# Sub-layer-norm sum of squares moved from the Vector engine to the Scalar engine inside the differential-attention loop, and the last adaLN product rescheduled

A Trainium2 kernel in raw Bass, reviewed for correctness before it was run.

## The reference

~~~python
import math
import jax, jax.numpy as jnp
from jax import lax
import numpy as np
D_MODEL = 1024
BATCH = 1
SEQ = 256
DEPTH = 2
N_MIXERS = 2
N_DIFF = (DEPTH + 1) // 2
N_RET = DEPTH // 2
DA_HEADS = 8
DA_HEAD_DIM = 64
DA_V_DIM = 2 * DA_HEAD_DIM
Q_BLOCK = 128
RET_HEADS = 4
RET_DK = 256
RET_DV = 512
RET_CHUNK = 128
N_EXPERTS = 64
TOP_K = 8
N_GROUPS = 8
TOPK_GROUPS = 4
EXPERT_FF = 256
SHARED_FF = 256
ROUTED_SCALE = 2.5
DISPATCH_BLOCK = 128
EPS = 1e-6
kernel_name = "hybrid_diffattn_retnet_moe_adaln"
def rmsnorm(x, g):
    xf = x.astype(jnp.float32)
    y = xf * lax.rsqrt(jnp.mean(xf * xf, axis=-1, keepdims=True) + EPS)
    return (y * g.astype(jnp.float32)).astype(x.dtype)
def alibi_slopes(n_heads):
    return 2.0 ** (-8.0 * jnp.arange(1, n_heads + 1, dtype=jnp.float32) / n_heads)
def diff_attention(xn, w_in, w_out, lq1, lk1, lq2, lk2, subln_g, layer_idx):
    B, S, _ = xn.shape
    H, dh, dv = DA_HEADS, DA_HEAD_DIM, DA_V_DIM
    proj = xn @ w_in
    q, k, v = jnp.split(proj, [2 * H * dh, 4 * H * dh], axis=-1)
    q = q.reshape(B, S, 2 * H, dh).transpose(0, 2, 1, 3) * (dh ** -0.5)
    k = k.reshape(B, S, 2 * H, dh).transpose(0, 2, 1, 3)
    v = v.reshape(B, S, H, dv).transpose(0, 2, 1, 3)
    lam_init = 0.8 - 0.6 * math.exp(-0.3 * layer_idx)
    lam = (jnp.exp(jnp.sum(lq1.astype(jnp.float32) * lk1.astype(jnp.float32)))
           - jnp.exp(jnp.sum(lq2.astype(jnp.float32) * lk2.astype(jnp.float32))) + lam_init)
    slopes2 = jnp.repeat(alibi_slopes(H), 2)
    n_blk = S // Q_BLOCK
    q_blocks = q.reshape(B, 2 * H, n_blk, Q_BLOCK, dh).transpose(2, 0, 1, 3, 4)
    kpos = jnp.arange(S)
    def one_block(args):
        qb, b_idx = args
        qpos = b_idx * Q_BLOCK + jnp.arange(Q_BLOCK)
        dist = (qpos[:, None] - kpos[None, :]).astype(jnp.float32)
        s = jnp.einsum('bhqd,bhkd->bhqk', qb, k).astype(jnp.float32) - slopes2[:, None, None] * dist
        s = jnp.where(dist >= 0, s, -jnp.inf)
        p = jax.nn.softmax(s, axis=-1).reshape(B, H, 2, Q_BLOCK, S)
        a = p[:, :, 0] - lam * p[:, :, 1]
        return jnp.einsum('bhqk,bhkv->bhqv', a.astype(v.dtype), v)
    o = lax.map(one_block, (q_blocks, jnp.arange(n_blk)))
    o = o.transpose(1, 0, 3, 2, 4).reshape(B, S, H, dv)
    o = rmsnorm(o, subln_g) * (1.0 - lam_init)
    return o.reshape(B, S, H * dv) @ w_out
def retention(xn, w_in, w_out, gn_g):
    B, S, _ = xn.shape
    H, dk, dv, C = RET_HEADS, RET_DK, RET_DV, RET_CHUNK
    n_c = S // C
    proj = (xn @ w_in).astype(jnp.float32)
    q, k, v, g = jnp.split(proj, [H * dk, 2 * H * dk, 2 * H * dk + H * dv], axis=-1)
    q = q.reshape(B, n_c, C, H, dk).transpose(1, 0, 3, 2, 4)
    k = k.reshape(B, n_c, C, H, dk).transpose(1, 0, 3, 2, 4) * (dk ** -0.5)
    v = v.reshape(B, n_c, C, H, dv).transpose(1, 0, 3, 2, 4)
    log_g = jnp.log1p(-(2.0 ** (-5.0 - jnp.arange(H, dtype=jnp.float32))))
    idx = jnp.arange(C, dtype=jnp.float32)
    diff = idx[:, None] - idx[None, :]
    decay = jnp.where(diff >= 0, jnp.exp(log_g[:, None, None] * jnp.maximum(diff, 0.0)), 0.0)
    zeta = jnp.exp(log_g[:, None] * (C - 1 - idx))
    xi = jnp.exp(log_g[:, None] * (idx + 1))
    g_c = jnp.exp(log_g * C)
    def step(R, inp):
        qc, kc, vc = inp
        inner = jnp.einsum('bhid,bhjd->bhij', qc, kc) * decay
        o = (jnp.einsum('bhij,bhjv->bhiv', inner, vc)
             + jnp.einsum('bhid,bhdv->bhiv', qc, R) * xi[:, :, None])
        R = g_c[:, None, None] * R + jnp.einsum('bhjd,bhjv->bhdv', kc * zeta[:, :, None], vc)
        return R, o
    R0 = jnp.zeros((B, H, dk, dv), jnp.float32)
    _, o = lax.scan(step, R0, (q, k, v))
    o = o.transpose(1, 0, 3, 2, 4).reshape(B, S, H, dv)
    o = rmsnorm(o, gn_g.reshape(H, dv))
    y = jax.nn.silu(g) * o.reshape(B, S, H * dv)
    return y.astype(xn.dtype) @ w_out
def moe(xm, router_w, router_b, w1, w3, w2, s_w1, s_w3, s_w2):
    B, S, D = xm.shape
    T = B * S
    E, K, BLK = N_EXPERTS, TOP_K, DISPATCH_BLOCK
    xt = xm.reshape(T, D)
    scores = jax.nn.sigmoid((xt @ router_w).astype(jnp.float32))
    choice = scores + router_b.astype(jnp.float32)
    grp = choice.reshape(T, N_GROUPS, E // N_GROUPS)
    grp_score = lax.top_k(grp, 2)[0].sum(-1)
    _, grp_idx = lax.top_k(grp_score, TOPK_GROUPS)
    grp_mask = jax.nn.one_hot(grp_idx, N_GROUPS, dtype=jnp.float32).sum(1) > 0
    choice = jnp.where(jnp.repeat(grp_mask, E // N_GROUPS, axis=1), choice, -jnp.inf)
    _, top_idx = lax.top_k(choice, K)
    top_w = jnp.take_along_axis(scores, top_idx, axis=1)
    top_w = top_w / jnp.sum(top_w, axis=-1, keepdims=True) * ROUTED_SCALE
    A = T * K
    flat_e = top_idx.reshape(A).astype(jnp.int32)
    flat_tok = jnp.arange(A, dtype=jnp.int32) // K
    flat_w = top_w.reshape(A)
    order = jnp.argsort(flat_e)
    e_s, tok_s, w_s = flat_e[order], flat_tok[order], flat_w[order]
    counts = jnp.bincount(flat_e, length=E).astype(jnp.int32)
    starts = jnp.cumsum(counts) - counts
    pad_counts = (counts + BLK - 1) // BLK * BLK
    pad_ends = jnp.cumsum(pad_counts)
    pad_starts = pad_ends - pad_counts
    dest = pad_starts[e_s] + jnp.arange(A, dtype=jnp.int32) - starts[e_s]
    n_blocks = -(-A // BLK) + E
    P = n_blocks * BLK
    buf_tok = jnp.full((P,), T, jnp.int32).at[dest].set(tok_s)
    buf_w = jnp.zeros((P,), jnp.float32).at[dest].set(w_s)
    blk_e = jnp.minimum(jnp.searchsorted(pad_ends, jnp.arange(n_blocks, dtype=jnp.int32) * BLK,
                                         side='right'), E - 1)
    x_pad = jnp.concatenate([xt, jnp.zeros((1, D), xt.dtype)], axis=0)
    def blk_step(acc, inp):
        tok, wgt, e = inp
        xb = x_pad[tok]
        h = jax.nn.silu(xb @ w1[e]) * (xb @ w3[e])
        yb = (h @ w2[e]) * wgt[:, None].astype(xb.dtype)
        return acc.at[tok].add(yb), None
    acc0 = jnp.zeros((T + 1, D), xt.dtype)
    acc, _ = lax.scan(blk_step, acc0,
                      (buf_tok.reshape(n_blocks, BLK), buf_w.reshape(n_blocks, BLK), blk_e))
    shared = (jax.nn.silu(xt @ s_w1) * (xt @ s_w3)) @ s_w2
    return (acc[:T] + shared).reshape(B, S, D)
def setup_inputs(seed: int = 0) -> dict:
    key = jax.random.key(seed)
    ks = jax.random.split(key, 25)
    D, F, SF, E = D_MODEL, EXPERT_FF, SHARED_FF, N_EXPERTS
    nrm = lambda k, shape, s: jax.random.normal(k, shape, jnp.float32) * s
    gain = lambda k, shape: 1.0 + 0.02 * jax.random.normal(k, shape, jnp.float32)
    ret_in = 2 * RET_HEADS * RET_DK + 2 * RET_HEADS * RET_DV
    return {
        "x": nrm(ks[0], (BATCH, SEQ, D), 1.0),
        "c": nrm(ks[1], (BATCH, D), 1.0),
        "norm_mix": gain(ks[2], (DEPTH, D)),
        "norm_ffn": gain(ks[3], (DEPTH, D)),
        "ada_w": nrm(ks[4], (DEPTH, D, 6 * D), 0.5 * D ** -0.5),
        "ada_b": nrm(ks[5], (DEPTH, 6 * D), 0.02),
        "da_w_in": nrm(ks[6], (N_DIFF, D, 6 * DA_HEADS * DA_HEAD_DIM), D ** -0.5),
        "da_w_out": nrm(ks[7], (N_DIFF, DA_HEADS * DA_V_DIM, D), (DA_HEADS * DA_V_DIM) ** -0.5),
        "da_lq1": nrm(ks[8], (N_DIFF, DA_HEAD_DIM), 0.1),
        "da_lk1": nrm(ks[9], (N_DIFF, DA_HEAD_DIM), 0.1),
        "da_lq2": nrm(ks[10], (N_DIFF, DA_HEAD_DIM), 0.1),
        "da_lk2": nrm(ks[11], (N_DIFF, DA_HEAD_DIM), 0.1),
        "da_subln": gain(ks[12], (N_DIFF, DA_V_DIM)),
        "ret_w_in": nrm(ks[13], (N_RET, D, ret_in), D ** -0.5),
        "ret_w_out": nrm(ks[14], (N_RET, RET_HEADS * RET_DV, D), (RET_HEADS * RET_DV) ** -0.5),
        "ret_gn": gain(ks[15], (N_RET, RET_HEADS * RET_DV)),
        "router_w": nrm(ks[16], (DEPTH, D, E), D ** -0.5),
        "router_b": nrm(ks[17], (DEPTH, E), 0.01),
        "exp_w1": nrm(ks[18], (DEPTH, E, D, F), D ** -0.5),
        "exp_w3": nrm(ks[19], (DEPTH, E, D, F), D ** -0.5),
        "exp_w2": nrm(ks[20], (DEPTH, E, F, D), F ** -0.5),
        "sh_w1": nrm(ks[21], (DEPTH, D, SF), D ** -0.5),
        "sh_w3": nrm(ks[22], (DEPTH, D, SF), D ** -0.5),
        "sh_w2": nrm(ks[23], (DEPTH, SF, D), SF ** -0.5),
        "final_norm": gain(ks[24], (D,)),
    }
def reference(x, c, norm_mix, norm_ffn, ada_w, ada_b, da_w_in, da_w_out, da_lq1, da_lk1,
              da_lq2, da_lk2, da_subln, ret_w_in, ret_w_out, ret_gn, router_w, router_b,
              exp_w1, exp_w3, exp_w2, sh_w1, sh_w3, sh_w2, final_norm):
    for i in range(DEPTH):
        mod = jax.nn.silu(c) @ ada_w[i] + ada_b[i]
        sh_a, sc_a, g_a, sh_f, sc_f, g_f = jnp.split(mod[:, None, :], 6, axis=-1)
        h = rmsnorm(x, norm_mix[i]) * (1.0 + sc_a) + sh_a
        j = i // N_MIXERS
        if i % N_MIXERS == 0:
            y = diff_attention(h, da_w_in[j], da_w_out[j], da_lq1[j], da_lk1[j],
                               da_lq2[j], da_lk2[j], da_subln[j], i)
        else:
            y = retention(h, ret_w_in[j], ret_w_out[j], ret_gn[j])
        x = x + g_a * y
        h = rmsnorm(x, norm_ffn[i]) * (1.0 + sc_f) + sh_f
        x = x + g_f * moe(h, router_w[i], router_b[i], exp_w1[i], exp_w3[i], exp_w2[i],
                          sh_w1[i], sh_w3[i], sh_w2[i])
    return rmsnorm(x, final_norm)
_drawn_inputs = setup_inputs
def setup_inputs(seed=0):
    import zlib
    import numpy as np
    out = dict(_drawn_inputs(seed))
    spreads = {}
    factors = {'da_lk1': 4.382, 'da_lq2': 4.776, 'ret_gn': 6.727, 'final_norm': 2.847}
    for name, (base, spread) in spreads.items():
        noise = np.random.default_rng([zlib.crc32(name.encode()), seed]).standard_normal(out[name].shape)
        drawn = base * np.exp(spread * noise) if base else spread * noise
        out[name] = __import__('jax').numpy.asarray(drawn.astype(out[name].dtype))
    for name, factor in factors.items():
        out[name] = (out[name] * factor).astype(out[name].dtype)
    return out
~~~

## The kernel before

This version passed the check below.

Parts that the change does not touch are left out, as marked.

~~~python
import math
from contextlib import ExitStack
import concourse.bass as bass
from concourse import mybir
F32 = mybir.dt.float32
BF16 = mybir.dt.bfloat16
F32R = mybir.dt.float32r
I32 = mybir.dt.int32
ALU = mybir.AluOpType
ACT = mybir.ActivationFunctionType
AX_X = mybir.AxisListType.X
P = 128
EPS = 1e-6
RING = 12
TW = 2048
SLOTS = 64
DA_HEADS, DA_DH = 8, 64
RET_HEADS, RET_DK = 4, 256
GROUPS, TOPG, TOPK = 8, 4, 8
ROUTED_SCALE = 2.5
FAR = 1e30
LATER = [(1, s) for s in range(4)] + [(0, s) for s in range(2, 6)] + [(1, 4), (1, 5)]
AT_PROJ = [2, 5, 8, 11]
AT_ITEM = [1, 3, 6, 9, 11, 14]
def plan_stream():
    later = [[("ada", l, 4 * s + q) for q in range(4)] for l, s in LATER]
    order = [("ada", 0, i) for i in range(8)]
    for i in range(12):
        order.append(("mix_in", 0, i))
        if i in AT_PROJ:
            order += later[AT_PROJ.index(i)]
    order += sum(later[4:], [])
    order += [("mix_out", 0, i) for i in range(4)]
    order += [("shared", 0, i) for i in range(3)] + [("pad",)] * 2
    moe = {0: len(order)}
    order += [("expert", 0, i) for i in range(192)]
    order += [("mix_in", 1, i) for i in range(24)] + [("mix_out", 1, i) for i in range(8)]
    order += [("shared", 1, i) for i in range(3)] + [("pad",)]
    moe[1] = len(order)
    order += [("expert", 1, i) for i in range(192)]
    return order, moe
def trunk(nc, x, c, norm_mix, norm_ffn, ada_w, ada_b, da_w_in, da_w_out, da_lq1, da_lk1, da_lq2, da_lk2,
          da_subln, ret_w_in, ret_w_out, ret_gn, router_w, router_b, exp_w1, exp_w3, exp_w2,
          sh_w1, sh_w3, sh_w2, final_norm, out):
    _, T, D = x.shape
    TC, KD = T // P, D // P
    E = router_w.shape[2]
    PAIRS = E // 2
    NH = D // 512
    LAM_INIT = 0.8 - 0.6 * math.exp(-0.3 * 0)
    DEPTH = 2
    DA_ITEMS = 2 * DA_HEADS
    order, MOE0 = plan_stream()
    where = {key: n for n, key in enumerate(order) if key[0] != "pad"}
    loads = [sum(1 for m in range(n % RING, n + 1, RING) if order[m][0] != "pad") for n in range(len(order))]
    assert all(MOE0[l] % 3 == 0 for l in range(DEPTH))
    with ExitStack() as ctx:
        def sb(name, shape, dt=F32):
            return ctx.enter_context(nc.sbuf_tensor(name, shape, dt))
        def sb2(name, width):
            with nc.sbuf_tensor(name + "_r", [P, width], F32R) as as_f32r:
                pass
            return sb(name, [P, width]), as_f32r
        def sem(name):
            return ctx.enter_context(nc.semaphore(name))
        ring, ring_r = zip(*(sb2(f"ring{i}", 3 * TW) for i in range(RING // 3)))
        X = sb("X", [P, TC, D])
        HH, HH_r = sb2("HH", 2 * TC * D)
        h = HH[:, 0:TC * D].rearrange("p (c d) -> p c d", c=TC)
        hT_hi = HH_r[:, TC * D:].rearrange("p (k t) -> p k t", k=KD)
        mods, mods_r = sb2("mods", 6 * D)
# ... lines 72 to 94 left out
        rb = sb("rb", [P, DEPTH, E])
        soft = sb("soft", [P, 3, 2 * DA_HEADS, 2])
        decay = sb("decay", [P, RET_HEADS, T])
        ret_s = sb("ret_s", [P, T + P])
        ss = sb("ss", [P, 16])
        rs = sb("rs", [P, 16])
        banks = [ctx.enter_context(nc.psum_tensor(f"bank{i}", [P, 512], F32)) for i in range(8)]
        mod_dram = nc.dram_tensor("mod_dram", [DEPTH, 6, D], F32, kind="Internal").ap()
        mrow0 = arena[:, 6144:6656].rearrange("p (s n) -> p s n", s=2)
        brow0 = arena[:, 6912:7424].rearrange("p (s n) -> p s n", s=2)
        nrow0 = arena[:, 7424:7680].rearrange("p (s n) -> p s n", s=1)
        mrow = HH[:, 0:2560].rearrange("p (s n) -> p s n", s=10)
        browA = HH[:, 2560:3584].rearrange("p (s n) -> p s n", s=4)
        nrowA = HH[:, 3584:3840].rearrange("p (s n) -> p s n", s=1)
        browB = arena[:, 8192:9728].rearrange("p (s n) -> p s n", s=6)
        nrowB = arena[:, 9728:10240].rearrange("p (s n) -> p s n", s=2)
# ... lines 111 to 114 left out
        da_v = arena[:, 4096:6144].rearrange("p (c d) -> p c d", c=TC)
        da_o = arena[:, 6144:8192].rearrange("p (c h d) -> p c h d", c=TC, h=DA_HEADS)
        da_oT = arena_r[:, 0:2048]
        da_s = arena[:, 10240:11264].rearrange("p (b m k) -> p b m k", b=2, m=2)
        da_a = arena[:, 11264:11776].rearrange("p (b k) -> p b k", b=2)
        da_aT = arena[:, 11776:12288].rearrange("p (b k q) -> p b k q", b=2, k=2)
        ret_v = arena[:, 4096:8192].rearrange("p (c d) -> p c d", c=TC)
        ret_sg = arena[:, 8192:12288].rearrange("p (c t) -> p c t", c=16)
        ret_yT = arena_r[:, 0:4096]
        ret_o = HH[:, :].rearrange("p (c h d) -> p c h d", c=TC, h=RET_HEADS)
        oT_full_at = {0: arena[:, 2048:4096], 1: arena[:, 4096:8192]}
        oT_lo = {0: arena_r[:, 2048:4096], 1: arena_r[:, 4096:8192]}
        high = {("mix_in", 0): (arena_r[:, 10240:12288], arena_r[:, 6144:8192]),
                ("mix_in", 1): (mods_r[:, 3 * D:5 * D], HH_r[:, 0:2 * D]),
                ("mix_out", 0): (arena_r[:, 4096:6144], arena_r[:, 10240:12288]),
                ("mix_out", 1): (mods_r[:, 3 * D:5 * D], arena_r[:, 8192:10240]),
                ("shared", 0): (arena_r[:, 10240:12288], arena_r[:, 3072:5120]),
                ("shared", 1): (arena_r[:, 10240:12288], arena_r[:, 3072:5120])}
        rw_hi = arena_r[:, 8192:9216].rearrange("p (k m) -> p k m", k=KD)
        rw_lo = arena_r[:, 9216:10240].rearrange("p (k m) -> p k m", k=KD)
        da_sq = arena[:, 2048:4096].rearrange("p (c h d) -> p c h d", c=TC, h=DA_HEADS)
        ret_junk = cb.rearrange("p k m -> p (k m)").bitcast(BF16)
        parts = arena[:, 0:3072].bitcast(BF16).rearrange("p (c r d) -> p c r d", c=TC, r=3)
        xg = arena[:, 8736:9760].rearrange("p (k n) -> p k n", k=KD)
        y = arena_r[:, 3072:5120].rearrange("p (r d) -> p r d", r=2)
        S = arena_r[:, 5120:5376]
        Pg = arena[:, 5376:5504].bitcast(BF16).rearrange("p (c n) -> p c n", c=TC)
        sg = arena[:, 5760:6272]
        eh = arena[:, 6272:6528].rearrange("p (b n) -> p b n", b=2)
        ehT = arena[:, 6528:6784].rearrange("p (b n) -> p b n", b=2)
        marks = arena[:, 10210:10212]
        wparts = arena[:, 9760:9952].bitcast(BF16).rearrange("p (c e r) -> p c e r", c=TC, r=3)
        wrest = arena[:, 9952:10080].rearrange("p (c e) -> p c e", c=TC)
        scoreT = arena[:, 6784:7040]
        w_slot = arena[:, 10208:10209]
        shT = arena[:, 6784:7296].rearrange("p (b t) -> p b t", b=2)
        score = arena[:, 7296:7424].rearrange("p (c e) -> p c e", c=TC)
        choice = arena[:, 7424:7552].rearrange("p (c e) -> p c e", c=TC)
        masked = arena[:, 7552:7680].rearrange("p (c e) -> p c e", c=TC)
# ... lines 154 to 176 left out
        c_silu, cb_ready = sem("c_silu"), sem("cb_ready")
        ada_done, bank_rows_read, rows_ready, row0_ready = (
            sem(n) for n in ("ada_done", "bank_rows_read", "rows_ready", "row0_ready"))
        mod_T_in = [sem(f"mod_T_in{n}") for n in range(4)]
        h_full = sem("h_full")
# ... lines 182 to 187 left out
        proj_done, proj_out = sem("proj_done"), sem("proj_out")
        scored, s_ready, exp_done, a_ready, a_turned, aT_ready, pv_done, o_ready = (
            sem(n) for n in ("scored", "s_ready", "exp_done", "a_ready", "a_turned", "aT_ready", "pv_done", "o_ready"))
        o_meansq, o_root, o_normed, o_turned, oT_unused = (
            sem(n) for n in ("o_meansq", "o_root", "o_normed", "o_turned", "oT_ready"))
        o_sumsq = sem("o_sumsq")
        lam_sums, lam_exp = sem("lam_sums"), sem("lam_exp")
        decay_arg, decay_exp, decay_ready = sem("decay_arg"), sem("decay_exp"), sem("decay_ready")
# ... lines 196 to 201 left out
        U = [{n: sem(f"{n}{l}") for n in (
# ... lines 203 to 267 left out
        def _(pool):
# ... lines 269 to 299 left out
            nc.gpsimd.memset(ret_s[:, :], 0.0).then_inc(pool_consts, 1)
            def store_rows(l, first, at, count):
                pool.wait_ge(rows_ready, at + count)
                for q in range(4):
                    pool.dma_start(mod_dram[l, first:first + count].rearrange("s (q n) -> q s n", q=4)[q:q + 1],
                                   mrow[32 * q:32 * q + 1, at:at + count, :]).then_inc(rows_stored, 16)
            def spread(l, first, count, done):
                for s in range(first, first + count):
# ... lines 308 to 312 left out
            for hd in range(RET_HEADS):
                nc.gpsimd.iota(decay[:, hd, :], pattern=[[1, T]], base=0, channel_multiplier=-1,
                               allow_small_or_imprecise_dtypes=True).then_inc(decay_arg, 1)
            pool.wait_ge(decay_exp, RET_HEADS)
            for hd in range(RET_HEADS):
                ins = nc.gpsimd.affine_select(out=decay[:, hd, :], in_=decay[:, hd, :], compare_op=ALU.is_ge, fill=0.0,
                                              base=0, pattern=[[1, T]], channel_multiplier=-1)
            ins.then_inc(decay_ready, 1)
            pool.wait_ge(proj_done, 12)
            nc.gpsimd.memset(HH[:, 2560:3840], 0.0).then_inc(rows_zero, 1)
            store_rows(1, 0, 0, 4)
            store_rows(0, 2, 4, 4)
# ... lines 325 to 376 left out
        def _(act):
# ... lines 378 to 383 left out
            nc.scalar.activation(cs[:, :], cT[:, :], ACT.Silu).then_inc(c_silu, 1)
            def release(k):
                act.sem_inc(tiles_used, k)
            norms = [0]
            def norm_stats():
# ... lines 389 to 396 left out
                act.wait_ge(meansq, n + 1)
                nc.scalar.activation(rs[:, 0:TC], ss[:, 0:TC], ACT.Sqrt).then_inc(root, 1)
                norms[0] += 1
            def evict_hT():
# ... lines 401 to 420 left out
            norm_stats()
            for hd in range(RET_HEADS):
                log_g = math.log1p(-(2.0 ** (-5.0 - hd)))
                act.wait_ge(decay_arg, hd + 1)
# ... lines 425 to 427 left out
            for s in range(2):
                act.wait_ge(ada_done, s + 1)
                release(4)
            proj = [0]
            def evict_proj(dst, func=None):
# ... lines 433 to 438 left out
                proj[0] += 1
                release(1)
            def mixer_out(l, tiles):
                for i in range(tiles):
                    act.wait_ge(out_done, (0 if l == 0 else 4) + i + 1)
                    release(1)
                    round_w("mix_out", l, i + 2)
            def moe(l):
# ... lines 447 to 457 left out
                nc.scalar.activation(sg, banks[0][:, :], ACT.Silu).then_inc(sh_silu, 1)
                release(2)
                act.wait_ge(sh_down, l + 1)
                release(MOE0[l] - where["shared", l, 2])
                act.wait_ge(route_ready, l + 1)
                u = U[l]
# ... lines 464 to 466 left out
                    n = act.value_load(npass[0:1, bass.ds(q, 1)], min_val=1, max_val=4)
                    with act.Fori(0, n) as i:
                        g = act.snap(unit, min_val=0, max_val=127)
                        act.wait_ge(u["gathered"], g * 2 + 1)
                        nc.scalar.copy(xg[:, 0:4, :], banks[2][:, :].rearrange("p (k n) -> p k n", k=4)).then_inc(u["xg_lo"], 1)
                        act.wait_ge(u["up_done"], g + 1)
                        nc.scalar.activation(sg[:, 0:256], banks[1][:, 0:256], ACT.Silu).then_inc(u["silu_done"], 1)
                        act.wait_ge(u["eh_turned"], g + 1)
                        nc.scalar.copy(ehT, banks[2][:, 0:256].rearrange("p (b n) -> p b n", b=2)).then_inc(u["ehT_ready"], 1)
                        for hf in range(NH):
                            act.wait_ge(u[f"down{hf}"], g + 1)
                            nc.scalar.copy(y[:, 0, 512 * hf:512 * hf + 512], banks[hf][:, :]).then_inc(u["y_hi"], 1)
                        act.reg_add(unit, unit, 1)
            def evict_aT(n):
                act.wait_ge(a_turned, n + 1)
                W = P * (1 + n % 2)
                nc.scalar.copy(da_aT[:, n % 2, 0:1 + n % 2, :], banks[5 + n % 2][:, 0:W].rearrange("p (b q) -> p b q", q=P)
                               ).then_inc(aT_ready, 1)
            evict_hT()
            round_w("mix_in", 0, 0)
            act.dma_start(gn[:, :], ret_gn.rearrange("a (c p) -> p (a c)", p=P), allow_slow_non_contiguous=True
                          ).then_inc(late_consts_in, 16)
            for l in range(DEPTH):
                act.dma_start(rw[:, :, E * l:E * (l + 1)], router_w[l].rearrange("(p k) e -> p k e", k=KD)).then_inc(late_consts_in, 16)
                act.dma_start(rb[:, l, :], router_b[l:l + 1, :].broadcast_to([P, E])).then_inc(late_consts_in, 16)
            act.wait_ge(rows_zero, 2)
            for q in range(4):
                act.dma_start(browB[32 * q:32 * q + 1, :, :],
                              ada_b[1:2].rearrange("a (s q n) -> q a s n", s=6, q=4)[q]).then_inc(rowsB_in, 16)
                for i, g in enumerate((norm_mix, norm_ffn)):
                    act.dma_start(nrowB[32 * q:32 * q + 1, i, :], g[1:2, 256 * q:256 * (q + 1)]).then_inc(rowsB_in, 16)
            round_w("mix_in", 0, 1)
            for i in range(12):
                if i < 4:
                    evict_proj(qT[:, 2 * i:2 * i + 2, :])
                elif i < 8:
                    evict_proj(kT[:, 2 * (i - 4):2 * (i - 4) + 2, :])
# ... lines 504 to 506 left out
                if i in AT_PROJ:
                    act.wait_ge(ada_done, 2 + AT_PROJ.index(i) + 1)
                    release(4)
            act.wait_ge(rows_zero, 3)
            for q in range(4):
                act.dma_start(browA[32 * q:32 * q + 1, :, :],
                              ada_b[0:1].rearrange("a (s q n) -> q a s n", s=6, q=4)[q, :, 2:6]).then_inc(rowsA_in, 16)
                act.dma_start(nrowA[32 * q:32 * q + 1, 0, :], norm_ffn[0:1, 256 * q:256 * (q + 1)]).then_inc(rowsA_in, 16)
            for n in range(2 * DA_HEADS):
                W = P * (1 + n % 2)
                if n >= 2 and n - 2 in AT_ITEM:
                    act.wait_ge(ada_done, 6 + AT_ITEM.index(n - 2) + 1)
                    release(4)
                act.wait_ge(s_ready, n + 1)
                for m in range(2):
                    nc.scalar.activation(da_s[:, n % 2, m, 0:W], da_s[:, n % 2, m, 0:W], ACT.Exp, scale=0.125,
                                         bias=soft[:, 0, n, m:m + 1], accum_out=soft[:, 1, n, m:m + 1]).then_inc(exp_done, 1)
                if n >= 1:
                    evict_aT(n - 1)
            evict_aT(2 * DA_HEADS - 1)
            for k, at in enumerate(AT_ITEM):
                if at >= DA_ITEMS - 2:
                    act.wait_ge(ada_done, 6 + k + 1)
                    release(4)
            act.wait_ge(pv_done, DA_ITEMS)
            round_w("mix_out", 0, 0)
            act.wait_ge(o_meansq, 1)
            nc.scalar.activation(rs[:, :], ss[:, :], ACT.Sqrt).then_inc(o_root, 1)
            round_w("mix_out", 0, 1)
            for m in range(4):
                act.wait_ge(o_turned, m + 1)
                nc.scalar.activation(oT_full_at[0][:, 512 * m:512 * m + 512], banks[m][:, :], ACT.Copy, scale=subs[:, 0:1]
                                     ).then_inc(oT_full, 1)
            for m in range(4):
                act.wait_ge(oT_full, m + 1)
                nc.scalar.copy(da_oT[:, 512 * m:512 * m + 512], oT_full_at[0][:, 512 * m:512 * m + 512]).then_inc(oT_hi, 1)
            mixer_out(0, 4)
            moe(0)
            round_w("mix_in", 1, 0)
            norm_stats()
            evict_hT()
            round_w("mix_in", 1, 1)
            for i in range(24):
                if i < 4:
                    evict_proj(qT[:, 2 * i:2 * i + 2, :])
                elif i < 8:
                    evict_proj(kT[:, 2 * (i - 4):2 * (i - 4) + 2, :])
                elif i < 16:
                    evict_proj(ret_v[:, :, 256 * (i - 8):256 * (i - 7)])
                else:
                    evict_proj(ret_sg[:, 2 * (i - 16):2 * (i - 16) + 2, :], ACT.Silu)
                round_w("mix_in", 1, i + 2)
            for n in range(2 * RET_HEADS):
                hd, qb = n // 2, n % 2
                act.wait_ge(pv_done, DA_ITEMS + n + 1)
                if n >= 1:
                    act.wait_ge(o_sumsq, n)
                nc.scalar.activation(ret_junk, banks[5 + n % 2][:, :], ACT.Square, accum_out=ss[:, n:n + 1]
                                     ).then_inc(o_sumsq, 1)
                nc.scalar.copy(ret_o[:, qb, hd, :], banks[5 + n % 2][:, :]).then_inc(o_ready, 1)
            act.wait_ge(o_meansq, 2)
            nc.scalar.activation(rs[:, 0:8], ss[:, 0:8], ACT.Sqrt).then_inc(o_root, 1)
            round_w("mix_out", 1, 0)
            for g in range(4):
                act.wait_ge(oT_full, 4 + 4 * (g + 1))
                nc.scalar.copy(ret_yT[:, 1024 * g:1024 * g + 1024], oT_full_at[1][:, 1024 * g:1024 * g + 1024]).then_inc(oT_hi, 1)
                if g == 1:
                    round_w("mix_out", 1, 1)
            mixer_out(1, 8)
            moe(1)
            norm_stats()
            for tc in range(TC):
                act.wait_ge(h_ready, 2 * 4 + tc + 1)
                act.dma_start(out[0, P * tc:P * (tc + 1), :], h[:, tc, :]).then_inc(written, 16)
            act.wait_ge(written, 16 * TC)
        @block.tensor
        def _(pe):
            def ada(l, s, bank):
# ... lines 585 to 587 left out
                for k in range(KD):
                    for q in range(4):
                        ins = nc.tensor.matmul(bank[32 * q:32 * q + 32, :],
                                               cb[:, k, :], tile_in(tiles[q])[:, k, :], start=(k == 0), stop=(k == KD - 1))
                ins.then_inc(ada_done, 1)
            norms = [0]
            def turn_h():
# ... lines 595 to 605 left out
            def product(out, a, b, first, last):
                for i, (x1, x2) in enumerate(((0, 0), (0, 1), (1, 0))):
                    ins = nc.tensor.matmul(out, a[x1], b[x2], start=(first and i == 0), stop=(last and i == 2),
                                           skip_group_check=True)
# ... lines 610 to 631 left out
            def mix_out(l, tiles, src):
                for i in range(tiles):
# ... lines 634 to 636 left out
                    for b in range(2):
                        for tc in range(TC):
                            for hf in range(NH):
                                at = T * (2 * i + b) + P * tc
                                ins = product(banks[4 + NH * tc + hf][:, :], [x[:, at:at + P] for x in src],
                                              [w[:, b, 512 * hf:512 * hf + 512] for w in ws], i == 0 and b == 0,
# ... lines 643 to 794 left out
            def turn_a(n):
                pe.wait_ge(a_ready, n + 1)
                if n >= 2:
                    pe.wait_ge(o_ready, n - 1)
                for kb in range(1 + n % 2):
                    ins = nc.tensor.transpose(banks[5 + n % 2][:, P * kb:P * kb + P], da_a[:, n % 2, P * kb:P * kb + P], ident[:, :])
# ... lines 801 to 820 left out
            pe.wait_ge(o_normed, 1)
            pe.wait_ge(bank_rows_read, len(LATER))
            for m in range(4):
                for hh in range(2):
# ... lines 825 to 834 left out
            def ret_scores(hd):
                if hd >= 2:
                    pe.wait_ge(s_ready, DA_ITEMS + hd - 1)
                bank = banks[hd % 2]
                for kk in range(2):
# ... lines 840 to 844 left out
            def ret_attend(hd):
                pe.wait_ge(s_ready, DA_ITEMS + hd + 1)
                v = [ret_v[:, jb, 512 * hd:512 * hd + 512] for jb in range(2)]
                if hd >= 1:
                    pe.wait_ge(o_ready, DA_ITEMS + 2 * hd - 1)
                nc.tensor.matmul(banks[5][:, :], ret_s[:, 0:P], v[0], start=True, stop=True).then_inc(pv_done, 1)
                if hd >= 1:
                    pe.wait_ge(o_ready, DA_ITEMS + 2 * hd)
                nc.tensor.matmul(banks[6][:, :], ret_s[:, P:T], v[0], start=True, stop=False)
                nc.tensor.matmul(banks[6][:, :], ret_s[:, T:T + P], v[1], start=False, stop=True).then_inc(pv_done, 1)
# ... lines 855 to 871 left out
        def _(dve):
# ... lines 873 to 880 left out
            step(nc.vector.tensor_tensor(lprod, lvec[:, 0:4:2, :], lvec[:, 1:4:2, :], ALU.mult))
            nc.vector.tensor_reduce(lsum[:, :], lprod, AX_X, ALU.add).then_inc(lam_sums, 1)
            nc.vector.tensor_scalar(subs[:, :], subg[:, :], 1.0 - LAM_INIT, None, ALU.mult)
            norms = [0]
            def norm_root(last=False):
                n = norms[0]
                dve.wait_ge(sumsq, TC * (n + 1))
                nc.vector.tensor_scalar(ss[:, 0:TC], ss[:, 0:TC], 1.0 / D, EPS, ALU.mult, ALU.add).then_inc(meansq, 1)
                dve.wait_ge(root, n + 1)
                step(nc.vector.reciprocal(rs[:, 0:TC], rs[:, 0:TC]))
                if not last:
                    for tc in range(TC):
                        nc.vector.tensor_scalar(h[:, tc, :], X[:, tc, :], rs[:, tc:tc + 1], None, ALU.mult).then_inc(h_ready, 1)
                norms[0] += 1
            def evict_hT():
# ... lines 896 to 909 left out
            def low_part(*key):
                dve.wait_ge(w_hi, split.index(key) + 1)
                nc.vector.tensor_tensor(slot_r(where[key]), slot(where[key]),
                                        high[key[0:2]][key[2] % 2], ALU.subtract).then_inc(w_lo, 1)
            def update_x(gate, done, at):
                for tc in range(TC):
                    dve.wait_ge(done, at[tc])
                    for hf in range(NH):
                        ins = nc.vector.tensor_tensor(h[:, tc, 512 * hf:512 * hf + 512], banks[4 + NH * tc + hf][:, :],
                                                      gains[:, gate, 512 * hf:512 * hf + 512], ALU.mult)
                    step(ins)
                    ins = nc.vector.tensor_tensor(X[:, tc, :], X[:, tc, :], h[:, tc, :], ALU.add).then_inc(x_new, 1)
            def moe(l):
                norm_root()
# ... lines 924 to 980 left out
                nc.vector.tensor_tensor(shT, sg.rearrange("p (b t) -> p b t", b=2),
                                        banks[1][:, :].rearrange("p (b t) -> p b t", b=2), ALU.mult).then_inc(sh_ready, 1)
                dve.wait_ge(ranks_done, l + 1)
                nc.vector.scalar_tensor_tensor(out=choice, in0=banks[3][:, 0:TC * E].rearrange("p (c e) -> p c e", c=TC),
# ... lines 985 to 996 left out
                with dve.Fori(0, PAIRS) as q:
                    n = dve.value_load(npass[0:1, bass.ds(q, 1)], min_val=1, max_val=4)
                    with dve.Fori(0, n):
# ... lines 1000 to 1010 left out
                        nc.vector.scalar_tensor_tensor(out=eh.rearrange("p b n -> p n b"),
                                                       in0=banks[1][:, 256:512].rearrange("p (n b) -> p n b", b=2),
                                                       scalar=w_slot, in1=sg[:, 0:256].rearrange("p (n b) -> p n b", b=2),
                                                       op0=ALU.mult, op1=ALU.mult).then_inc(u["eh_ready"], 1)
                        dve.wait_ge(u["combined"], g + 1)
                        nc.vector.tensor_copy(S, banks[3][:, 0:T]).then_inc(u["S_ready"], 1)
# ... lines 1017 to 1026 left out
            step(nc.vector.tensor_tensor(nlam[:, :], lexp[:, 1:2], lexp[:, 0:1], ALU.subtract))
            step(nc.vector.tensor_scalar(nlam[:, :], nlam[:, :], -LAM_INIT, None, ALU.add))
            dve.wait_ge(rows0_in, 16 * 8)
            dve.wait_ge(ada_done, 2)
            step(nc.vector.tensor_tensor(mrow0[:, 1, :], banks[4][:, 256:512], brow0[:, 1, :], ALU.add))
            nc.vector.scalar_tensor_tensor(out=mrow0[:, 1, :], in0=mrow0[:, 1, :], scalar=1.0, in1=nrow0[:, 0, :],
                                           op0=ALU.add, op1=ALU.mult).then_inc(row0_ready, 1)
            nc.vector.tensor_tensor(mrow0[:, 0, :], banks[4][:, 0:256], brow0[:, 0, :], ALU.add).then_inc(row0_ready, 1)
            dve.wait_ge(rows0_turned, 1)
            nc.vector.tensor_copy(mod_T[:, 0, 0:2, :], banks[5][:, 0:2 * KD].rearrange("p (s k) -> p s k", s=2)
                                  ).then_inc(mod_T_in[0], 1)
            evict_hT()
            def later_rows(k):
                l, sec = LATER[k]
                if k == 0:
                    dve.wait_ge(rowsB_in, 16 * 12)
                if k == 4:
                    dve.wait_ge(rowsA_in, 16 * 8)
                bias = browA[:, sec - 2, :] if l == 0 else browB[:, sec, :]
                dve.wait_ge(ada_done, 2 + k + 1)
                ins = nc.vector.tensor_tensor(mrow[:, k, :], banks[7 * (1 - k % 2)][:, 0:256], bias, ALU.add)
                ins.then_inc(bank_rows_read, 1)
                dve.wait_ge(bank_rows_read, k + 1)
                if sec % 3 == 1:
                    gain = nrowA[:, 0, :] if l == 0 else nrowB[:, sec // 3, :]
                    nc.vector.scalar_tensor_tensor(out=mrow[:, k, :], in0=mrow[:, k, :], scalar=1.0, in1=gain,
                                                   op0=ALU.add, op1=ALU.mult).then_inc(rows_ready, 1)
                else:
                    dve.sem_inc(rows_ready, 1)
            for i in range(12):
                low_part("mix_in", 0, i)
                if i - 1 in AT_PROJ:
                    later_rows(AT_PROJ.index(i - 1))
            later_rows(3)
            def finish_a(n):
                W = P * (1 + n % 2)
                dve.wait_ge(exp_done, 2 * n + 2)
                step(nc.vector.reciprocal(soft[:, 2, n, :], soft[:, 1, n, :]))
                step(nc.vector.tensor_tensor(soft[:, 2, n, 1:2], soft[:, 2, n, 1:2], nlam[:, :], ALU.mult))
                if n >= 2:
                    dve.wait_ge(a_turned, n - 1)
                step(nc.vector.tensor_scalar(da_a[:, n % 2, 0:W], da_s[:, n % 2, 0, 0:W], soft[:, 2, n, 0:1], None, ALU.mult))
                nc.vector.scalar_tensor_tensor(out=da_a[:, n % 2, 0:W], in0=da_s[:, n % 2, 1, 0:W], scalar=soft[:, 2, n, 1:2],
                                               in1=da_a[:, n % 2, 0:W], op0=ALU.mult, op1=ALU.add).then_inc(a_ready, 1)
            def keep_o(n):
                dve.wait_ge(pv_done, n + 1)
                nc.vector.tensor_copy(da_o[:, n % 2, n // 2, :], banks[5 + n % 2][:, T:T + P]).then_inc(o_ready, 1)
            for n in range(DA_ITEMS):
                hd, qb = n // 2, n % 2
                W = P * (1 + qb)
                slope = 2.0 ** (-8.0 * (hd + 1) / DA_HEADS)
                sn = da_s[:, n % 2, :, 0:W]
                dve.wait_ge(scored, n + 1)
                if n >= 2:
                    dve.wait_ge(a_ready, n - 1)
                for m in range(2):
                    ins = nc.vector.scalar_tensor_tensor(out=sn[:, m, :], in0=dist[:, T - W:T], scalar=-8.0 * slope,
                                                         in1=banks[1 + 2 * (n % 2) + m][:, 0:W], op0=ALU.mult, op1=ALU.add)
                step(ins)
                step(nc.vector.tensor_reduce(soft[:, 0, n, :], sn, AX_X, ALU.max))
                nc.vector.tensor_scalar(soft[:, 0, n, :], soft[:, 0, n, :], -0.125, None, ALU.mult).then_inc(s_ready, 1)
                if n >= 3:
                    keep_o(n - 3)
                if n >= 1:
                    finish_a(n - 1)
                if n >= 2 and n - 2 in AT_ITEM:
                    later_rows(4 + AT_ITEM.index(n - 2))
            finish_a(DA_ITEMS - 1)
            for n in range(DA_ITEMS - 3, DA_ITEMS):
                keep_o(n)
            for k, at in enumerate(AT_ITEM):
                if at >= DA_ITEMS - 2:
                    later_rows(4 + k)
            dve.wait_ge(o_ready, DA_ITEMS)
            for tc in range(TC):
                ins = nc.vector.tensor_tensor(da_sq[:, tc], da_o[:, tc], da_o[:, tc], ALU.mult)
            step(ins)
            step(nc.vector.tensor_reduce(ss[:, :], da_sq.rearrange("p c h d -> p (c h) d"), AX_X, ALU.add))
            nc.vector.tensor_scalar(ss[:, :], ss[:, :], 1.0 / P, EPS, ALU.mult, ALU.add).then_inc(o_meansq, 1)
            dve.wait_ge(o_root, 1)
            step(nc.vector.reciprocal(rs[:, :], rs[:, :]))
            o2 = da_o.rearrange("p c h d -> p (c h) d")
            nc.vector.tensor_tensor(o2, o2, rs[:, :].unsqueeze(2).to_broadcast([P, 2 * DA_HEADS, P]), ALU.mult
                                    ).then_inc(o_normed, 1)
            low_part("mix_out", 0, 0)
            low_part("mix_out", 0, 1)
            for m in range(4):
                dve.wait_ge(oT_hi, m + 1)
                nc.vector.tensor_tensor(oT_lo[0][:, 512 * m:512 * m + 512], oT_full_at[0][:, 512 * m:512 * m + 512],
                                        da_oT[:, 512 * m:512 * m + 512], ALU.subtract).then_inc(oT_split, 1)
            low_part("mix_out", 0, 2)
            low_part("mix_out", 0, 3)
            dve.wait_ge(rows_stored, 192)
            dve.wait_ge(gate_and_moe_mods, 64)
            update_x(2, out_done, (4, 4))
            moe(0)
            norm_root()
            evict_hT()
            for i in range(24):
                low_part("mix_in", 1, i)
            dve.wait_ge(decay_ready, 1)
            for hd in range(RET_HEADS):
                dve.wait_ge(scored, DA_ITEMS + hd + 1)
                if hd >= 1:
                    dve.wait_ge(pv_done, DA_ITEMS + 2 * hd)
                nc.vector.scalar_tensor_tensor(out=ret_s[:, 0:T], in0=banks[hd % 2][:, 0:T], scalar=RET_DK ** -0.5,
                                               in1=decay[:, hd, :], op0=ALU.mult, op1=ALU.mult)
                nc.vector.scalar_tensor_tensor(out=ret_s[:, T:T + P], in0=banks[hd % 2][:, T:T + P], scalar=RET_DK ** -0.5,
                                               in1=decay[:, hd, 0:P], op0=ALU.mult, op1=ALU.mult).then_inc(s_ready, 1)
            dve.wait_ge(o_sumsq, 2 * RET_HEADS)
            nc.vector.tensor_scalar(ss[:, 0:8], ss[:, 0:8], 1.0 / 512, EPS, ALU.mult, ALU.add).then_inc(o_meansq, 1)
            dve.wait_ge(o_root, 2)
            step(nc.vector.reciprocal(rs[:, 0:8], rs[:, 0:8]))
            dve.wait_ge(o_ready, DA_ITEMS + 2 * RET_HEADS)
            for n in range(2 * RET_HEADS):
                ins = nc.vector.tensor_scalar(ret_o[:, n % 2, n // 2, :], ret_o[:, n % 2, n // 2, :], rs[:, n:n + 1], None, ALU.mult)
            ins.then_inc(o_normed, 1)
            for ch in range(16):
                dve.wait_ge(o_turned, 4 + ch // 2 + 1)
                nc.vector.scalar_tensor_tensor(out=oT_full_at[1][:, T * ch:T * ch + T],
                                               in0=banks[(ch // 2) % 4][:, T * (ch % 2):T * (ch % 2) + T],
                                               scalar=gn[:, ch:ch + 1], in1=ret_sg[:, ch, :], op0=ALU.mult, op1=ALU.mult
                                               ).then_inc(oT_full, 1)
                if ch % 4 == 3:
                    g = ch // 4
                    if g == 0:
                        low_part("mix_out", 1, 0)
                    dve.wait_ge(oT_hi, 4 + g + 1)
# ... lines 1155 to 1164 left out
            for tc in range(TC):
                nc.vector.scalar_tensor_tensor(out=h[:, tc, :], in0=X[:, tc, :], scalar=rs[:, tc:tc + 1], in1=gains[:, 2, :],
                                               op0=ALU.mult, op1=ALU.mult).then_inc(h_ready, 1)
_INS = ["x", "c", "norm_mix", "norm_ffn", "ada_w", "ada_b", "da_w_in", "da_w_out", "da_lq1", "da_lk1", "da_lq2",
        "da_lk2", "da_subln", "ret_w_in", "ret_w_out", "ret_gn", "router_w", "router_b", "exp_w1", "exp_w3",
        "exp_w2", "sh_w1", "sh_w3", "sh_w2", "final_norm"]
_OUTS = [((1, 256, 1024), "float32")]
def kernel(**inputs):
# ... lines 1173 to 1178 left out
    for name in _INS:
        a = _np.ascontiguousarray(inputs[name])
        arrays[f"in_{name}_dram"] = a
        args.append(nc.dram_tensor(f"in_{name}_dram", a.shape, _mybir.dt.from_np(a.dtype), kind="ExternalInput").ap())
    for i, (shape, dtype) in enumerate(_OUTS):
        dt = _mybir.dt.from_np(_np.dtype(dtype))
        args.append(nc.dram_tensor(f"out_{i}_dram", shape, dt, kind="ExternalOutput").ap())
    trunk(nc, *args)
    r = _run(nc, [arrays], core_ids=[0])
    got = tuple(r.results[0][f"out_{i}_dram"] for i in range(len(_OUTS)))
    return got[0]
~~~

## The change

The sub-norm after differential attention needs a sum of squares for each of the 16 (head, query-block) outputs. The Vector engine used to compute these in one block after the last item. The change has the Scalar engine take each sum with a `Square` activation and `accum_out`, four items behind the attention pipeline, writing the elementwise result to a small two-slot scratch in an unused part of `HH`. The last two adaLN products move to items 12 and 15, and the final one's row eviction and ring release move after the normalisation, so that they leave the critical path.

~~~diff
--- before.py
+++ after.py
@@ -20,9 +20,9 @@
 ROUTED_SCALE = 2.5
 FAR = 1e30
 LATER = [(1, s) for s in range(4)] + [(0, s) for s in range(2, 6)] + [(1, 4), (1, 5)]
 AT_PROJ = [2, 5, 8, 11]
-AT_ITEM = [1, 3, 6, 9, 11, 14]
+AT_ITEM = [1, 3, 6, 9, 12, 15]
 def plan_stream():
     later = [[("ada", l, 4 * s + q) for q in range(4)] for l, s in LATER]
     order = [("ada", 0, i) for i in range(8)]
     for i in range(12):
@@ -131,9 +131,9 @@
                 ("shared", 0): (arena_r[:, 10240:12288], arena_r[:, 3072:5120]),
                 ("shared", 1): (arena_r[:, 10240:12288], arena_r[:, 3072:5120])}
         rw_hi = arena_r[:, 8192:9216].rearrange("p (k m) -> p k m", k=KD)
         rw_lo = arena_r[:, 9216:10240].rearrange("p (k m) -> p k m", k=KD)
-        da_sq = arena[:, 2048:4096].rearrange("p (c h d) -> p c h d", c=TC, h=DA_HEADS)
+        da_junk = HH[:, 3840:4096].rearrange("p (b d) -> p b d", b=2)
         ret_junk = cb.rearrange("p k m -> p (k m)").bitcast(BF16)
         parts = arena[:, 0:3072].bitcast(BF16).rearrange("p (c r d) -> p c r d", c=TC, r=3)
         xg = arena[:, 8736:9760].rearrange("p (k n) -> p k n", k=KD)
         y = arena_r[:, 3072:5120].rearrange("p (r d) -> p r d", r=2)
@@ -481,8 +481,13 @@
                 act.wait_ge(a_turned, n + 1)
                 W = P * (1 + n % 2)
                 nc.scalar.copy(da_aT[:, n % 2, 0:1 + n % 2, :], banks[5 + n % 2][:, 0:W].rearrange("p (b q) -> p b q", q=P)
                                ).then_inc(aT_ready, 1)
+            def square_o(n):
+                act.wait_ge(o_ready, n + 1)
+                nc.scalar.activation(da_junk[:, n % 2, :], da_o[:, n % 2, n // 2, :], ACT.Square,
+                                     accum_out=ss[:, DA_HEADS * (n % 2) + n // 2:DA_HEADS * (n % 2) + n // 2 + 1]
+                                     ).then_inc(o_sumsq, 1)
             evict_hT()
             round_w("mix_in", 0, 0)
             act.dma_start(gn[:, :], ret_gn.rearrange("a (c p) -> p (a c)", p=P), allow_slow_non_contiguous=True
                           ).then_inc(late_consts_in, 16)
@@ -522,18 +527,20 @@
                     nc.scalar.activation(da_s[:, n % 2, m, 0:W], da_s[:, n % 2, m, 0:W], ACT.Exp, scale=0.125,
                                          bias=soft[:, 0, n, m:m + 1], accum_out=soft[:, 1, n, m:m + 1]).then_inc(exp_done, 1)
                 if n >= 1:
                     evict_aT(n - 1)
+                if n >= 4:
+                    square_o(n - 4)
             evict_aT(2 * DA_HEADS - 1)
-            for k, at in enumerate(AT_ITEM):
-                if at >= DA_ITEMS - 2:
-                    act.wait_ge(ada_done, 6 + k + 1)
-                    release(4)
+            for n in range(DA_ITEMS - 4, DA_ITEMS):
+                square_o(n)
             act.wait_ge(pv_done, DA_ITEMS)
             round_w("mix_out", 0, 0)
             act.wait_ge(o_meansq, 1)
             nc.scalar.activation(rs[:, :], ss[:, :], ACT.Sqrt).then_inc(o_root, 1)
             round_w("mix_out", 0, 1)
+            act.wait_ge(ada_done, 2 + len(LATER))
+            release(4)
             for m in range(4):
                 act.wait_ge(o_turned, m + 1)
                 nc.scalar.activation(oT_full_at[0][:, 512 * m:512 * m + 512], banks[m][:, :], ACT.Copy, scale=subs[:, 0:1]
                                      ).then_inc(oT_full, 1)
@@ -559,9 +566,9 @@
             for n in range(2 * RET_HEADS):
                 hd, qb = n // 2, n % 2
                 act.wait_ge(pv_done, DA_ITEMS + n + 1)
                 if n >= 1:
-                    act.wait_ge(o_sumsq, n)
+                    act.wait_ge(o_sumsq, DA_ITEMS + n)
                 nc.scalar.activation(ret_junk, banks[5 + n % 2][:, :], ACT.Square, accum_out=ss[:, n:n + 1]
                                      ).then_inc(o_sumsq, 1)
                 nc.scalar.copy(ret_o[:, qb, hd, :], banks[5 + n % 2][:, :]).then_inc(o_ready, 1)
             act.wait_ge(o_meansq, 2)
@@ -1093,22 +1100,17 @@
                     later_rows(4 + AT_ITEM.index(n - 2))
             finish_a(DA_ITEMS - 1)
             for n in range(DA_ITEMS - 3, DA_ITEMS):
                 keep_o(n)
-            for k, at in enumerate(AT_ITEM):
-                if at >= DA_ITEMS - 2:
-                    later_rows(4 + k)
             dve.wait_ge(o_ready, DA_ITEMS)
-            for tc in range(TC):
-                ins = nc.vector.tensor_tensor(da_sq[:, tc], da_o[:, tc], da_o[:, tc], ALU.mult)
-            step(ins)
-            step(nc.vector.tensor_reduce(ss[:, :], da_sq.rearrange("p c h d -> p (c h) d"), AX_X, ALU.add))
+            dve.wait_ge(o_sumsq, DA_ITEMS)
             nc.vector.tensor_scalar(ss[:, :], ss[:, :], 1.0 / P, EPS, ALU.mult, ALU.add).then_inc(o_meansq, 1)
             dve.wait_ge(o_root, 1)
             step(nc.vector.reciprocal(rs[:, :], rs[:, :]))
             o2 = da_o.rearrange("p c h d -> p (c h) d")
             nc.vector.tensor_tensor(o2, o2, rs[:, :].unsqueeze(2).to_broadcast([P, 2 * DA_HEADS, P]), ALU.mult
                                     ).then_inc(o_normed, 1)
+            later_rows(len(LATER) - 1)
             low_part("mix_out", 0, 0)
             low_part("mix_out", 0, 1)
             for m in range(4):
                 dve.wait_ge(oT_hi, m + 1)
@@ -1132,9 +1134,9 @@
                 nc.vector.scalar_tensor_tensor(out=ret_s[:, 0:T], in0=banks[hd % 2][:, 0:T], scalar=RET_DK ** -0.5,
                                                in1=decay[:, hd, :], op0=ALU.mult, op1=ALU.mult)
                 nc.vector.scalar_tensor_tensor(out=ret_s[:, T:T + P], in0=banks[hd % 2][:, T:T + P], scalar=RET_DK ** -0.5,
                                                in1=decay[:, hd, 0:P], op0=ALU.mult, op1=ALU.mult).then_inc(s_ready, 1)
-            dve.wait_ge(o_sumsq, 2 * RET_HEADS)
+            dve.wait_ge(o_sumsq, DA_ITEMS + 2 * RET_HEADS)
             nc.vector.tensor_scalar(ss[:, 0:8], ss[:, 0:8], 1.0 / 512, EPS, ALU.mult, ALU.add).then_inc(o_meansq, 1)
             dve.wait_ge(o_root, 2)
             step(nc.vector.reciprocal(rs[:, 0:8], rs[:, 0:8]))
             dve.wait_ge(o_ready, DA_ITEMS + 2 * RET_HEADS)
~~~

## The check

The check is the build for the chip, then a run in the instruction-level simulator with its race detector on. The run must end, and the outputs must be finite and agree with the reference within bounds. The ways it can end:

A. it passes
B. a data race: two accesses to the same memory (SBUF, PSUM or DRAM) that nothing orders, a PSUM bank conflict among them
C. a semaphore race: a wait that different increments can meet, or an increment or clear that is not ordered with a wait and can change what the wait sees
D. deadlock or hang: instructions wait on each other for ever, whether the build finds the cycle, the simulator stops, or the run times out
E. NaN or inf turns up in an output or on the way
F. wrong values: finite, but they differ from the reference by more than the check allows
G. a read of memory that was never written or still holds another tile's data, or an access out of bounds
H. the build refuses the kernel: no space, an operand or instruction that the hardware rules do not allow, or a check of the builder such as low-precision accumulation
I. the chip stops the program with an error

## The review, before the run

**Ring and adaLN products.** The later products occupy tiles 36..59 and `mix_out` occupies 60..63, which reuse the slots of 48..51. By ACT item 14 (12 + 2), 36 + 5·4 = 56 tiles are released, so `round_w("mix_out", 0, 0)` and `(…, 1)` cannot starve. The last `release(4)` waits for `ada_done` 2 + 10 = 12 and still precedes the releases in `mixer_out`. Release order is kept.

**Bank 0.** `later_rows(9)` reads bank 0 after `o_normed`. The PE turns o into banks 0..3 only after `pe.wait_ge(bank_rows_read, len(LATER))`. This is safe and has no cycle, provided the omitted PE loop issues its product at `n in AT_ITEM`, including n = 15.

**Counts.** `o_sumsq` reaches 16 in attention and 24 after retention. The waits became `DA_ITEMS`, `DA_ITEMS + n` and `DA_ITEMS + 2 * RET_HEADS`, and only ACT increments it. `o_ready` reaches 16 from `keep_o` before ACT adds its own increments. `rows_ready` still reaches 10 before DVE waits for `rows_stored` 192.

**Layout.** The column `DA_HEADS * (n % 2) + n // 2` matches `"p c h d -> p (c h) d"`. Each `ss` column is written once, and DVE rescales after `o_sumsq` 16. The formula is unchanged.

**`da_o`.** ACT reads after `o_ready` n + 1. DVE scales it in place only after `o_root`, which follows every square.

**`da_junk` against other users.** Columns 3840..4095 lie beyond `mrow`, `browA`, `nrowA` and the pool memset. The old `hT_hi` readers finished with the projections. The next `hT_hi` writers come after DVE's `o_sumsq` wait.

**`da_junk` against itself.** This deserves the least trust. `square_o(n)` and `square_o(n - 2)` write the same 128 columns, and `square_o` waits only for `o_ready`. The kernel does not treat issue order on the Scalar or Vector engine as ordering. Retention waits `act.wait_ge(o_sumsq, DA_ITEMS + n)` before rewriting `ret_junk`, although a copy stands between the two squares. DVE waits for its own `a_ready` before rewriting `da_s`. The Trainium skill's VectorE page likewise says that a pipeline drain does not stand in for a semaphore between dependent instructions on one engine.

Inside the loop another chain supplies the order. `square_o(n - 4)` is in item n. `square_o(n - 2)` is in item n + 2, after `evict_aT(n + 1)` has waited for `a_turned` n + 2. That needs `a_ready` n + 2, hence `exp_done` 2n + 4, an Exp of item n + 1 issued after the earlier square. Two slots are just enough there.

The tail loses that chain. The ACT order is Exp(15), evict_aT(14), Sq11, evict_aT(15), Sq12, Sq13, Sq14, Sq15.
- Sq12 after Sq10: `a_turned` 16 implies Exp(15) finished, so Sq10 has finished. Safe.
- Sq13 after Sq11 (slot 1): `a_turned` 16 and `o_ready` 14 prove only Exp(15) and `aT_ready` 14. Both precede Sq11.
- Sq14 after Sq12 (slot 0): `o_ready` 15 needs `pv_done` 15 and so `aT_ready` 15, which precedes Sq12.
- Sq15 after Sq13 (slot 1): `o_ready` 16 proves evict_aT(15) at most, which precedes Sq13.

Three write-after-write pairs therefore have no completion wait between them. The scratch is never read, so values would stay right, but a race detector judges accesses, not use. A wait such as `act.wait_ge(o_sumsq, n - 1)` for n ≥ 2 would close all three. The forecast turns on whether the detector counts two writes by one engine, which the self-waits in the passing version suggest.

**Other letters.** The build sees ordinary SBUF activations of 128 columns. There is no unwritten read. A hang would need a surprise in the omitted PE loop.

A 0.28, B 0.60, C 0.02, D 0.05, E 0.01, F 0.02, G 0.01, H 0.01, I 0.00

Forecast: B.

## The result

The version failed with a data race.

~~~text
RaceCondition: Single-core race (core 0)
WRITE(HH) without proper synchronization with prior op WRITE(HH) which is Activation instruction #132, but this WRITE is only synchronized with Activation instructions through #130.
Prior Instruction I-889 : ACT Activation wait:S[o_ready]>=12 out=[dt.float32@HH_set+3968:[[4096, 128], [1, 128]], dt.float32@ss_set+13:[[16, 128], [1, 1]]] in=[dt.float32@arena_set+7808:[[12288, 128], [1, 128]], 0, 1, 0] func=ActivationFunctionType.Square  update:S[o_sumsq]++1
Current Instruction I-895 : ACT Activation wait:S[o_ready]>=14 out=[dt.float32@HH_set+3968:[[4096, 128], [1, 128]], dt.float32@ss_set+14:[[16, 128], [1, 1]]] in=[dt.float32@arena_set+7936:[[12288, 128], [1, 128]], 0, 1, 0] func=ActivationFunctionType.Square  update:S[o_sumsq]++1
~~~

## The repair

A later version passed the same check. Against the failing version:

~~~diff
--- before.py
+++ after.py
@@ -478,18 +478,20 @@
                             nc.scalar.copy(y[:, 0, 512 * hf:512 * hf + 512], banks[hf][:, :]).then_inc(u["y_hi"], 1)
                         act.reg_add(unit, unit, 1)
             def evict_aT(n):
                 act.wait_ge(a_turned, n + 1)
                 W = P * (1 + n % 2)
                 nc.scalar.copy(da_aT[:, n % 2, 0:1 + n % 2, :], banks[5 + n % 2][:, 0:W].rearrange("p (b q) -> p b q", q=P)
                                ).then_inc(aT_ready, 1)
             def square_o(n):
                 act.wait_ge(o_ready, n + 1)
+                if n >= 2:
+                    act.wait_ge(o_sumsq, n - 1)
                 nc.scalar.activation(da_junk[:, n % 2, :], da_o[:, n % 2, n // 2, :], ACT.Square,
                                      accum_out=ss[:, DA_HEADS * (n % 2) + n // 2:DA_HEADS * (n % 2) + n // 2 + 1]
                                      ).then_inc(o_sumsq, 1)
             evict_hT()
             round_w("mix_in", 0, 0)
             act.dma_start(gn[:, :], ret_gn.rearrange("a (c p) -> p (a c)", p=P), allow_slow_non_contiguous=True
                           ).then_inc(late_consts_in, 16)
             for l in range(DEPTH):
                 act.dma_start(rw[:, :, E * l:E * (l + 1)], router_w[l].rearrange("(p k) e -> p k e", k=KD)).then_inc(late_consts_in, 16)
~~~

## Why

**The fault.** The new scratch `da_junk` has two slots of 128 columns, chosen by `da_junk[:, n % 2, :]`. `square_o(n)` therefore writes the same bytes as `square_o(n - 2)`. The only wait in the helper is `act.wait_ge(o_ready, n + 1)`, which says that the Vector engine has stored output n. It says nothing about whether the square two items back has finished writing.

**Which trips the tool names.** The operands identify them.
- The prior write goes to `ss_set+13` and waits for `S[o_ready]>=12`, so n = 11: column 8·1 + 5 = 13. Its scratch starts at HH 3840 + 128 = 3968.
- The current write goes to `ss_set+14` and waits for `S[o_ready]>=14`, so n = 13: column 8·1 + 6 = 14, with the same scratch start.

**Why the loop itself holds.** Inside the loop, item n issues its two Exps, then `evict_aT(n - 1)`, then `square_o(n - 4)`. The next square on a slot comes two items later, behind an `evict_aT` whose `a_turned` wait goes through `a_ready` and `exp_done` to an Exp issued after the earlier square. The order is real, but it is borrowed from the attention chain.

**Why the tail does not.** After the loop the calls come in a row. From item 15 on, the Scalar engine's order is Exp(15) twice, `evict_aT(14)`, square 11, `evict_aT(15)`, then squares 12, 13, 14 and 15. Before square 13 the engine has seen two relevant facts.
- `a_turned` 16, which leads back through `a_ready` 16 to `exp_done` 32, the second Exp of item 15.
- `o_ready` 14, given by `keep_o(13)`. On the Vector engine that call stands after `finish_a(DA_ITEMS - 1)`, so it also leads back to `exp_done` 32.

Both end at the second Exp of item 15, which was issued before square 11. The message agrees if each activation and copy counts as one: square 11 is #132, `evict_aT(14)` #131, and the second Exp #130, the point through which the tool sees synchronisation. That numbering is a reading of the code; the tool does not print it for the Exp.

By the same count squares 14 after 12 and 15 after 13 are also unordered. The run stopped at the first pair, so those two are not run in the failing version.

**The repair.** The whole difference is `if n >= 2:` with `act.wait_ge(o_sumsq, n - 1)`. Each square increments `o_sumsq` once, in order, and no other increment comes before retention. The value n − 1 thus means that squares 0 to n − 2 have completed. For n = 13 the wait is for 12, which is reached only when square 11 is done.

This cures the ordering: it waits on the completion of exactly the write that is about to be overwritten, and it covers the loop and all three tail pairs. It cannot deadlock, since the awaited square stands earlier in the same queue.

**Lines without part in it.** The repair leaves all of these alone, and the repaired version passed:
- the new `AT_ITEM`;
- the moved `later_rows(len(LATER) - 1)` and the moved `release(4)`;
- the shifted retention counts such as `DA_ITEMS + n`;
- the removal of `da_sq`.

**Not settled.** No run shows whether more slots, or a wait in the tail alone, would also pass. The runs do not show what the added wait costs in time.

## On a chip

Probably only the checker objects: the overlapping writes land in scratch whose squares no shown line reads, while the sums that matter go to different `ss` columns. The code supports this, and the Trainium skill's page "PSUM — Partial Sum Buffer" states that the ScalarE queue is strict FIFO; neither that page nor any run shows when two successive activations' writes land on a chip.

## The review in hindsight

The review was right, down to the pair. The deciding step was to leave the loop's steady state and write out the order on the Scalar engine after it: "Exp(15), evict_aT(14), Sq11, evict_aT(15), Sq12, Sq13, Sq14, Sq15". It then asked for each repeated slot which completed instruction the waits prove. For square 13 it found that the waits "prove only Exp(15) and `aT_ready` 14. Both precede Sq11", which is what the tool reported.

The detector's strictness was the open question. The review inferred it from the code, chiefly from `act.wait_ge(o_sumsq, DA_ITEMS + n)` in front of the rewrite of `ret_junk` (`act.wait_ge(o_sumsq, n)` in the passing version); the run settled it. The wait it proposed, `act.wait_ge(o_sumsq, n - 1)` for n ≥ 2, is the repair that passed.

One small flaw is in the support it drew from the skill. The cited warning on the VectorE page concerns a read after a write, while this fault is a write after a write on ScalarE. The self-wait in the passing version was the stronger evidence.

## What to carry to other kernels

When a change adds a small rotating scratch, count for every reuse of a slot which completion the waits actually prove, even if one engine makes both writes and nothing reads the result. Do this separately for the code that drains a pipeline after its loop: there the interleaved waits that ordered the steady state may be gone. Where one compute engine makes all the increments in order, as here, a wait on the scratch's own completion semaphore, set to the count of the previous user of the slot, gives an order between those writes that does not depend on neighbouring work.
